# Rescheduling the hand-over from the direct products to the Strassen-style jobs in the up stages, with scratch buffers moved

A Trainium2 kernel in raw Bass, reviewed for correctness before it was run.

## The reference

~~~python
import jax, jax.numpy as jnp
from jax import lax
import numpy as np
D_MODEL = 1024
BATCH = 1
SEQ = 512
DEPTH = 1
DEC_BATCH = 1
DEC_SEQ = 32
PAST_LEN = 128
CHUNK = 64
WINDOW = 128
WIN_CHUNKS = WINDOW // CHUNK
BAND = (WIN_CHUNKS + 1) * CHUNK
D_MIX = D_MODEL
HEAD_DIM = 64
N_HEADS = 8
N_KV_HEADS = 2
GQA_GROUP = N_HEADS // N_KV_HEADS
D_ATTN = N_HEADS * HEAD_DIM
D_KV = N_KV_HEADS * HEAD_DIM
D_CONV = D_MIX - D_ATTN
CONV_WIDTH = 3
D_FF = 2816
D_PLE = 256
RMS_EPS = 1e-6
ATTN_SCALE = HEAD_DIM ** -0.5
Q_END = D_ATTN
K_END = Q_END + D_KV
V_END = K_END + D_KV
B_END = V_END + D_CONV
C_END = B_END + D_CONV
D_IN = C_END + D_CONV
kernel_name = 'hymba_swa_sink_shortconv_macaron_ple_step'
def rms_norm(x, g):
    x32 = x.astype(jnp.float32)
    y = x32 * lax.rsqrt(jnp.mean(x32 * x32, axis=-1, keepdims=True) + RMS_EPS)
    return (y * g.astype(jnp.float32)).astype(x.dtype)
def swiglu_ffn(x, w_gate_up, w_down):
    g, u = jnp.split(x @ w_gate_up, 2, axis=-1)
    return (jax.nn.silu(g) * u) @ w_down
def sink_softmax(scores, sinks):
    s = sinks.astype(jnp.float32).reshape(N_KV_HEADS, GQA_GROUP)[:, :, None, None]
    m = jnp.maximum(jnp.max(scores, axis=-1, keepdims=True), s)
    e = jnp.exp(scores - m)
    return e / (jnp.sum(e, axis=-1, keepdims=True) + jnp.exp(s - m))
def window_attention_prompt(q, k, v, sinks):
    b, s = q.shape[:2]
    n_c = s // CHUNK
    qc = q.reshape(b, n_c, CHUNK, N_KV_HEADS, GQA_GROUP, HEAD_DIM)
    def band(t):
        tc = t.reshape(b, n_c, CHUNK, N_KV_HEADS, HEAD_DIM)
        tp = jnp.pad(tc, ((0, 0), (WIN_CHUNKS, 0), (0, 0), (0, 0), (0, 0)))
        return jnp.concatenate([tp[:, j:j + n_c] for j in range(WIN_CHUNKS + 1)], axis=2)
    kb, vb = band(k), band(v)
    key_chunk = jnp.arange(n_c)[:, None] - WIN_CHUNKS + (jnp.arange(BAND) // CHUNK)[None, :]
    valid = (key_chunk >= 0)[None, :, None, None, None, :]
    scores = jnp.einsum('bcqkgd,bcskd->bckgqs', qc, kb, preferred_element_type=jnp.float32) * ATTN_SCALE
    scores = jnp.where(valid, scores, -jnp.inf)
    probs = sink_softmax(scores, sinks).astype(vb.dtype)
    out = jnp.einsum('bckgqs,bcskd->bcqkgd', probs, vb)
    return out.reshape(b, s, D_ATTN), k[:, -WINDOW:], v[:, -WINDOW:]
def window_attention_sample(q, k, v, sinks, k_cache, v_cache):
    b, t = q.shape[:2]
    qg = q.reshape(b, t, N_KV_HEADS, GQA_GROUP, HEAD_DIM)
    kk = jnp.concatenate([k_cache.astype(k.dtype), k], axis=1)
    vv = jnp.concatenate([v_cache.astype(v.dtype), v], axis=1)
    scores = jnp.einsum('bqkgd,bskd->bkgqs', qg, kk, preferred_element_type=jnp.float32) * ATTN_SCALE
    probs = sink_softmax(scores, sinks).astype(vv.dtype)
    out = jnp.einsum('bkgqs,bskd->bqkgd', probs, vv)
    return out.reshape(b, t, D_ATTN), kk[:, -WINDOW:], vv[:, -WINDOW:]
def gated_short_conv(b_gate, c_gate, xv, conv_prev, conv_w):
    cin = c_gate * xv
    padded = jnp.concatenate([conv_prev.astype(cin.dtype), cin], axis=1)
    t = cin.shape[1]
    conv = padded[:, 0:t] * conv_w[0]
    for j in range(1, CONV_WIDTH):
        conv = conv + padded[:, j:j + t] * conv_w[j]
    return b_gate * conv, padded[:, -(CONV_WIDTH - 1):]
def encoder_layer(x, p, attend, conv_prev,
                  norm_ffn1_pre, w_ffn1_gate_up, w_ffn1_down, norm_ffn1_post,
                  norm_mix_pre, w_in, conv_w, attn_sinks, norm_attn_out, norm_conv_out, w_out, norm_mix_post,
                  norm_ffn2_pre, w_ffn2_gate_up, w_ffn2_down, norm_ffn2_post,
                  norm_ple_pre, w_ple_gate, w_ple_proj, norm_ple_post):
    r = x + 0.5 * rms_norm(swiglu_ffn(rms_norm(x, norm_ffn1_pre), w_ffn1_gate_up, w_ffn1_down), norm_ffn1_post)
    z = rms_norm(r, norm_mix_pre) @ w_in
    b, t = z.shape[:2]
    q = z[..., :Q_END].reshape(b, t, N_HEADS, HEAD_DIM)
    k = z[..., Q_END:K_END].reshape(b, t, N_KV_HEADS, HEAD_DIM)
    v = z[..., K_END:V_END].reshape(b, t, N_KV_HEADS, HEAD_DIM)
    attn_out, k_state, v_state = attend(q, k, v, attn_sinks)
    conv_out, conv_state = gated_short_conv(z[..., V_END:B_END], z[..., B_END:C_END], z[..., C_END:], conv_prev, conv_w)
    mixed = jnp.concatenate([rms_norm(attn_out, norm_attn_out), rms_norm(conv_out, norm_conv_out)], axis=-1) @ w_out
    r = r + rms_norm(mixed, norm_mix_post)
    r = r + 0.5 * rms_norm(swiglu_ffn(rms_norm(r, norm_ffn2_pre), w_ffn2_gate_up, w_ffn2_down), norm_ffn2_post)
    gate = jax.nn.sigmoid(rms_norm(r, norm_ple_pre) @ w_ple_gate)
    r = r + rms_norm(gate * (p @ w_ple_proj), norm_ple_post)
    return r, k_state, v_state, conv_state
def setup_inputs(seed: int = 0) -> dict:
    key = jax.random.key(seed)
    ks = iter(jax.random.split(key, 40))
    nrm = lambda shape, scale=1.0: jax.random.normal(next(ks), shape, jnp.float32) * scale
    gain = lambda dim: 1.0 + nrm((DEPTH, dim), 0.01)
    return {
        'x_prompt': nrm((BATCH, SEQ, D_MODEL)),
        'x_sample': nrm((DEC_BATCH, DEC_SEQ, D_MODEL)),
        'cache_attn_k': nrm((DEPTH, DEC_BATCH, WINDOW, N_KV_HEADS, HEAD_DIM)),
        'cache_attn_v': nrm((DEPTH, DEC_BATCH, WINDOW, N_KV_HEADS, HEAD_DIM)),
        'cache_conv': nrm((DEPTH, DEC_BATCH, CONV_WIDTH - 1, D_CONV)),
        'p_prompt': nrm((DEPTH, BATCH, SEQ, D_PLE)),
        'p_sample': nrm((DEPTH, DEC_BATCH, DEC_SEQ, D_PLE)),
        'norm_ffn1_pre': gain(D_MODEL),
        'w_ffn1_gate_up': nrm((DEPTH, D_MODEL, 2 * D_FF), D_MODEL ** -0.5),
        'w_ffn1_down': nrm((DEPTH, D_FF, D_MODEL), D_FF ** -0.5),
        'norm_ffn1_post': gain(D_MODEL),
        'norm_mix_pre': gain(D_MODEL),
        'w_in': nrm((DEPTH, D_MODEL, D_IN), D_MODEL ** -0.5),
        'conv_w': nrm((DEPTH, CONV_WIDTH, D_CONV), CONV_WIDTH ** -0.5),
        'attn_sinks': nrm((DEPTH, N_HEADS), 0.5),
        'norm_attn_out': gain(D_ATTN),
        'norm_conv_out': gain(D_CONV),
        'w_out': nrm((DEPTH, D_MIX, D_MODEL), D_MIX ** -0.5),
        'norm_mix_post': gain(D_MODEL),
        'norm_ffn2_pre': gain(D_MODEL),
        'w_ffn2_gate_up': nrm((DEPTH, D_MODEL, 2 * D_FF), D_MODEL ** -0.5),
        'w_ffn2_down': nrm((DEPTH, D_FF, D_MODEL), D_FF ** -0.5),
        'norm_ffn2_post': gain(D_MODEL),
        'norm_ple_pre': gain(D_MODEL),
        'w_ple_gate': nrm((DEPTH, D_MODEL, D_MODEL), D_MODEL ** -0.5),
        'w_ple_proj': nrm((DEPTH, D_PLE, D_MODEL), D_PLE ** -0.5),
        'norm_ple_post': gain(D_MODEL),
    }
def reference(x_prompt, x_sample, cache_attn_k, cache_attn_v, cache_conv, p_prompt, p_sample,
              norm_ffn1_pre, w_ffn1_gate_up, w_ffn1_down, norm_ffn1_post,
              norm_mix_pre, w_in, conv_w, attn_sinks, norm_attn_out, norm_conv_out, w_out, norm_mix_post,
              norm_ffn2_pre, w_ffn2_gate_up, w_ffn2_down, norm_ffn2_post,
              norm_ple_pre, w_ple_gate, w_ple_proj, norm_ple_post):
    hp, hs = x_prompt, x_sample
    kp_list, vp_list, cp_list, ksm_list, vsm_list, csm_list = [], [], [], [], [], []
    for i in range(DEPTH):
        w = (norm_ffn1_pre[i], w_ffn1_gate_up[i], w_ffn1_down[i], norm_ffn1_post[i],
             norm_mix_pre[i], w_in[i], conv_w[i], attn_sinks[i], norm_attn_out[i], norm_conv_out[i], w_out[i],
             norm_mix_post[i], norm_ffn2_pre[i], w_ffn2_gate_up[i], w_ffn2_down[i], norm_ffn2_post[i],
             norm_ple_pre[i], w_ple_gate[i], w_ple_proj[i], norm_ple_post[i])
        conv_zero = jnp.zeros((hp.shape[0], CONV_WIDTH - 1, D_CONV), hp.dtype)
        hp, kp, vp, cp = encoder_layer(hp, p_prompt[i], window_attention_prompt, conv_zero, *w)
        attend_sample = lambda q, k, v, s, ck=cache_attn_k[i], cv=cache_attn_v[i]: window_attention_sample(q, k, v, s, ck, cv)
        hs, ksm, vsm, csm = encoder_layer(hs, p_sample[i], attend_sample, cache_conv[i], *w)
        kp_list.append(kp); vp_list.append(vp); cp_list.append(cp)
        ksm_list.append(ksm); vsm_list.append(vsm); csm_list.append(csm)
    new_k_prompt = jnp.stack(kp_list)
    new_v_prompt = jnp.stack(vp_list)
    new_conv_prompt = jnp.stack(cp_list)
    new_k_sample = jnp.stack(ksm_list)
    new_v_sample = jnp.stack(vsm_list)
    new_conv_sample = jnp.stack(csm_list)
    return (hp, hs, new_k_prompt, new_v_prompt, new_conv_prompt, new_k_sample, new_v_sample, new_conv_sample)
_drawn_inputs = setup_inputs
def setup_inputs(seed=0):
    import zlib
    import numpy as np
    out = dict(_drawn_inputs(seed))
    spreads = {}
    factors = {'norm_ffn1_pre': 5.996,
     'norm_ffn1_post': 8.0,
     'norm_mix_pre': 3.765,
     'attn_sinks': 64.0,
     'norm_attn_out': 198.06,
     'norm_conv_out': 198.196,
     'norm_mix_post': 46.658,
     'norm_ffn2_pre': 197.291,
     'norm_ffn2_post': 200.0,
     'norm_ple_pre': 171.639,
     'norm_ple_post': 200.0,
     'cache_conv': 4.669}
    for name, (base, spread) in spreads.items():
        noise = np.random.default_rng([zlib.crc32(name.encode()), seed]).standard_normal(out[name].shape)
        drawn = base * np.exp(spread * noise) if base else spread * noise
        out[name] = __import__('jax').numpy.asarray(drawn.astype(out[name].dtype))
    for name, factor in factors.items():
        out[name] = (out[name] * factor).astype(out[name].dtype)
    return out
~~~

## The kernel before

This version passed the check below.

Parts that the change does not touch are left out, as marked.

~~~python
from contextlib import ExitStack
import concourse.bass as bass
from concourse import mybir
F32 = mybir.dt.float32
F32R = mybir.dt.float32r
ALU = mybir.AluOpType
ACT = mybir.ActivationFunctionType
AX_X = mybir.AxisListType.X
P = 128
SLOTS = 4
MAXK = 11
A, B = 0, 1
def encoder_layer(nc, t):
    SEQ, D = t["x_prompt"].shape[1:]
    DEC = t["x_sample"].shape[1]
    T = SEQ + DEC
    HT = T // 2
    KD = D // P
    FF = t["w_ffn1_down"].shape[1]
    KF = FF // P
    WINDOW = t["cache_attn_k"].shape[2]
    KP = t["p_prompt"].shape[3] // P
    DA = t["norm_attn_out"].shape[1]
    KA = DA // P
    CHUNK, DH = 64, 64
    SCALE = DH ** -0.5
    EPS = 1e-6
    NCH = SEQ // CHUNK
    TB = SEQ - HT
    XT = SEQ // P + 1
    VE = DA + 2 * P
    assert KF == 2 * MAXK and KD + KP <= MAXK and WINDOW == P and D == 2 * DA and KD == 8 and KA == 4
    MIX = ["k", "v", "q0", "q1", "q2", "q3", "c0", "x0", "c1", "x1", "b0", "b1",
           "c2", "x2", "c3", "x3", "b2", "b3"]
    NCL = 4
    NJ = KF - NCL
    STAGES = [("up1", 2 * KF, 4 * NCL, KD), ("down1", 0, 2 * KD, 0), ("mix", len(MIX), 2 * len(MIX), KD),
              ("out", KD, 2 * KD, KD), ("up2", 2 * KF, 4 * NCL, KD), ("down2", 0, 2 * KD, 0),
              ("ple", KD, 4 * KD, KD + KP)]
    C0, U0, stage_of, width_of, loads_of = {}, {}, [], [], []
# ... lines 41 to 48 left out
    NCHUNK = chunks
    DOWN_GROUPS = KD // 2
    LEAD = 3
    slot_of = [(c + (2 if c >= C0["mix"] + MIX.index("b2") else 0)) % SLOTS for c in range(NCHUNK)]
    for c in [*range(C0["mix"], C0["mix"] + 12), *range(C0["ple"], NCHUNK)]:
        slot_of[c] = (0, 3, 1, 2)[slot_of[c]]
# ... lines 55 to 59 left out
    def job_of(c):
        j = c - C0[stage_of[c]]
        return j // 2 - NCL if stage_of[c][:2] == "up" and j >= 2 * NCL else None
    split_no = []
    for c in range(NCHUNK):
        split_no.append((split_no[-1] if c else 0) + (job_of(c) is None))
    HK, CT, NP = KD, KF - 2 * KD, KD // 2
    WIDE = [(p, i) for p in (1, 2, 6, 7, 5, 4, 3) for i in range(NP)]
    PLAIN = [("even", i, h) for g in (0, 2) for h in (A, B) for i in (g, g + 1)] + \
            [("odd", i, h) for h in (A, B) for i in range(NP)]
    WEIGHTS_OF = [(p, i) for p in (1, 2, "even", 6, 7, 5, 4, "odd", 3) for i in range(NP)]
    NRING = 7 * NP
    QSUMS = [(kind, i) for i in range(NP) for kind in ("s0", "x")]
    TORDER = (1, 2, 6, 7, 5, 4, 3)
    PAIRS = [(i, h) for g in range(0, NCL, 2) for h in (0, 1) for i in range(g, min(g + 2, NCL))]
    SEVEN = [(j - late, p) for j in range(NJ)
# ... lines 76 to 87 left out
    BLOCK = {1: (0, 0), 2: (0, 1), 7: (1, 2), 5: (1, 3), 6: (2, 4), 3: (2, 5), 4: (3, 6)}
    TOKENS = {1: 0, 2: 1, 6: 2, 7: 3, 5: 4, 3: 5, 4: 6}
    B_ORDER = (1, 0, 2, 3, 4, 5, 6)
    SPLITS = ((0, 2), (2, 4), (4, 6), (6, 7))
# ... lines 92 to 98 left out
    CHAIN = [(None, "norm_ffn1_pre"), ("norm_ffn1_post", "norm_mix_pre"), ("norm_mix_post", "norm_ffn2_pre"),
             ("norm_ffn2_post", "norm_ple_pre"), ("norm_ple_post", None)]
    FFN = {"up1": 0, "down1": 0, "up2": 1, "down2": 1}
    SQ0 = {"start": 0, "down1": 16, "mix": 48, "out": 64, "down2": 96, "ple": 128}
    Y0 = {"down1": 0, "out": 2 * KD, "down2": 4 * KD}
    PAIR0 = {"up1": 0, "up2": 2 * NCL, "ple": 4 * NCL}
    AFTER_DOWN = {"mix": "down1", "ple": "down2"}
    SUM0 = {"start": 0, "down1": 2, "mix": 6, "out": 10, "down2": 14, "ple": 18}
    SUM_HALF = [A, B] + [A, A, B, B] + [A, A, B, B] + [A, B, A, B] + [A, A, B, B] + [A, B]
    SUMMED = [8, 16, 24, 32, 40, 48, 52, 62, 60, 64, 76, 80, 88, 96, 104, 112, 120, 128, 140, 144]
    PLE_UNITS = [(i, h) for g in (0, 2) for h in (A, B) for i in (g, g + 1)]
    TASKS = [(c, p) for p in range(2) for c in range(NCH)] + [("sample", 0)]
    NTASK = len(TASKS)
    MIX_ATTN0 = 10
    ctx = ExitStack()
    with ctx:
        def sb(name, shape, dt=F32):
            return ctx.enter_context(nc.sbuf_tensor(name, shape, dt))
        def sem(name):
            return ctx.enter_context(nc.semaphore(name))
        def at(offset, *shapes):
            with ExitStack() as o:
                if offset:
                    o.enter_context(nc.sbuf_tensor(f"before_{shapes[0][0]}", [P, offset // 4], F32))
                tiles = [o.enter_context(nc.sbuf_tensor(n, s, d)) for n, s, d in shapes]
# ... lines 124 to 135 left out
        TILE = T * 4
        RAW, WEIGHTS = 0, SLOTS * MAXK * P * 4
        X_LO = WEIGHTS + 2 * SLOTS * MAXK * P * 4
        X_HI_B = X_LO + KD * TILE
        LOWER = X_HI_B + 2 * TILE
        UPPER = LOWER + KF * TILE
        X_HI_A = UPPER + KF * TILE
        BLK = 4 * P
        JOB = 2 * 7 * BLK * 4
        raw = at(RAW, ("raw", [P, SLOTS, MAXK, P], F32))
        w_split = at(WEIGHTS, ("w_split", [P, SLOTS, 2, MAXK, P], F32R))
        x_lo = at(X_LO, ("x_lo", [P, KD, T], F32R))
        x_hi_b = at(X_HI_B, ("x_hi_b", [P, 2, T], F32R))
        x_hi_a = at(X_HI_A, ("x_hi_a", [P, KD - 2, T], F32R))
        h_raw = at(LOWER, ("h_raw", [P, KF, T], F32))
        h_lo = at(LOWER, ("h_lo", [P, KF, T], F32R))
        KIB = 1024
        QUADS_AT = (RAW, WEIGHTS + 12 * KIB, X_LO, WEIGHTS + JOB)
        quads = [at(a, (f"quad{q}", [P, NP, HK, P], F32)) for q, a in enumerate(QUADS_AT)]
        quads_lo = [at(a, (f"quad{q}_lo", [P, NP, HK, P], F32R)) for q, a in enumerate(QUADS_AT)]
        ring = at(WEIGHTS, ("ring", [P, 3, HK, P], F32R))
        sum_first, sum_last = at(X_LO + 16 * KIB, ("sum_first", [P, HK, P], F32)), at(RAW + 16 * KIB, ("sum_last", [P, HK, P], F32))
        sum_first_lo = at(X_LO + 16 * KIB, ("sum_first_lo", [P, HK, P], F32R))
        sum_last_lo = at(RAW + 16 * KIB, ("sum_last_lo", [P, HK, P], F32R))
        even_raw, even_lo = at(RAW + 16 * KIB, ("even_raw", [P, 2, CT, P], F32)), at(RAW + 16 * KIB, ("even_lo", [P, 2, CT, P], F32R))
        odd_raw, odd_lo = at(RAW, ("odd_raw", [P, 3, 2, CT, P], F32)), at(RAW, ("odd_lo", [P, 3, 2, CT, P], F32R))
        odd_last_raw = at(UPPER + 14 * TILE, ("odd_last_raw", [P, 2, CT, P], F32))
        odd_last_lo = at(UPPER + 14 * TILE, ("odd_last_lo", [P, 2, CT, P], F32R))
        last_hi = at(UPPER + 18 * TILE, ("last_hi", [P, 2, HK, P], F32R))
        th0, th1 = at(UPPER, ("th0", [P, HK, HT], F32R)), at(UPPER + 8 * TILE, ("th1", [P, HK, HT], F32R))
        ts2, ts2_lo = at(UPPER + 4 * TILE, ("ts2", [P, HK, HT], F32)), at(UPPER + 4 * TILE, ("ts2_lo", [P, HK, HT], F32R))
        ts3, ts3_lo = at(UPPER + 14 * TILE, ("ts3", [P, HK, HT], F32)), at(UPPER + 14 * TILE, ("ts3_lo", [P, HK, HT], F32R))
        ts4, ts4_lo = at(UPPER + 18 * TILE, ("ts4", [P, HK, HT], F32)), at(UPPER + 18 * TILE, ("ts4_lo", [P, HK, HT], F32R))
        rest_hi = at(X_HI_A, ("rest_hi", [P, CT, T], F32R))
        y_even_a = at(UPPER + 12 * TILE, ("y_even_a", [P, NP, HT], F32))
        y_odd_b = at(UPPER + 4 * TILE, ("y_odd_b", [P, NP, HT], F32))
        x_hi_up, x_lo_up = at(LOWER + 6 * TILE, ("x_hi_up", [P, KD, T], F32R), ("x_lo_up", [P, KD, T], F32R))
        w_early = [at(LOWER + 2 * TILE, ("w_early0", [P, 2, KD, P], F32R)),
                   at(UPPER + 8 * TILE, ("w_early1", [P, 2, KD, P], F32R)),
                   at(UPPER + 12 * TILE, ("w_early2", [P, 2, KD, P], F32R))]
        raw_up, s31 = at(RAW, ("raw_up", [P, SLOTS, KD, P], F32), ("s31", [P, 2, BLK], F32))
        x12 = at(RAW + SLOTS * KD * P * 4, ("x12", [P, 4, HT], F32))
        w_up, s24_first = at(WEIGHTS + JOB, ("w_up", [P, 3, 2, KD, P], F32R), ("s24_first", [P, 2, BLK], F32))
        odd_blocks, even_blocks, kept, s24_rest = at(
            WEIGHTS, ("odd_blocks", [P, 2, 7, BLK], F32R), ("even_blocks", [P, 2, 7, BLK], F32R),
            ("kept", [P, 4, HT], F32), ("s24_rest", [P, 2, BLK], F32))
        w_fourth = at(WEIGHTS + 16 * KIB, ("w_fourth", [P, 2, KD, P], F32R))
        w_up3 = at(WEIGHTS + 2 * JOB, ("w_up3", [P, 2, KD, P], F32R))
        t_hi, t_raw = at(UPPER, ("t_hi", [P, 7, 4, HT], F32R), ("t_raw", [P, 7, 4, HT], F32))
        t_lo = at(UPPER + 4 * 7 * HT * 4, ("t_lo", [P, 7, 4, HT], F32R))
        x_tok, g_rows = at(UPPER, ("x_tok", [P, XT, D], F32), ("g_rows", [nrows, P], F32))
        zq, cv, cinp, ac, zk, rs, den = at(
            LOWER, ("zq", [P, KA * T], F32), ("cv", [P, KA, T + 2], F32), ("cinp", [P, KA, T + 4], F32),
            ("ac", [P, KD, T], F32), ("zk", [P, T + WINDOW], F32), ("rs", [P, 2, 2], F32), ("den", [P, 2, 2], F32))
        m_lo = at(X_LO, ("m_lo", [P, KD, T], F32R))
        (m_hi, zv, v_band, v_mixed, probs, probs_t, k_cache, v_cache, k_new, k_own, v_own, conv_rows, conv_new, rmix, ssm,
         sinks, sink, nsink, mx, nm, se, es) = at(
             UPPER, ("m_hi", [P, KD, T], F32R), ("zv", [P, T], F32), ("v_band", [P, NCH - 1, P], F32), ("v_mixed", [P, NCH - 2, P], F32),
             ("probs", [P, 2, 2, 3 * CHUNK], F32), ("probs_t", [P, 2, 4, P], F32),
             ("k_cache", [P, P], F32), ("v_cache", [P, P], F32), ("k_new", [P, P], F32),
             ("k_own", [DEC, P], F32), ("v_own", [DEC, P], F32),
# ... lines 197 to 201 left out
        LATE = HT % P
# ... lines 203 to 206 left out
        bank = ctx.enter_context(nc.psum_tensor("bank", [P, 4, 512], F32))
        misc = ctx.enter_context(nc.psum_tensor("misc", [P, 4, 512], F32))
# ... lines 209 to 220 left out
        EARLY = range(C0["up2"], C0["up2"] + 3)
# ... lines 222 to 234 left out
        def job_blocks(j, part, first, last):
            return (odd_blocks if side(j) else even_blocks)[:, part, first:last, :]
        def job_raw(s, j):
            slot = slot_of[C0[s] + 2 * (NCL + j)]
            return raw_up[:, slot:slot + 2].rearrange("p s (b k) c -> p (s b) (k c)", b=2)
        def s24(j):
            return s24_rest if j else s24_first
        def split_source(s, j, n):
            return (job_raw(s, j)[:, 0:2], s31[:], s24(j)[:], job_raw(s, j)[:, 3:4])[n]
        p1_kept_at, u4_kept_at = kept[:, 0, :], kept[:, 1, :]
        def u2_kept_at(j):
            return kept[:, 2 + side(j), :]
        def gate_at(j):
            return (tG, ssq)[side(j)]
# ... lines 249 to 300 left out
        def y_mix(m, h):
            return y_out[:, m, h * HT:(h + 1) * HT]
        w_loaded = [sem(f"w_loaded{s}") for s in range(SLOTS)]
        hi_made, lo_made = sem("hi_made"), sem("lo_made")
        unit_done = sem("unit_done")
# ... lines 306 to 314 left out
        h_made = sem("h_made")
        x_scaled, t_made, t_hi_made, t_lo_made = sem("x_scaled"), sem("t_made"), sem("t_hi_made"), sem("t_lo_made")
        t2_added, t3_added, t4_added, t6_added = (sem(f"t{b}_added") for b in (2, 3, 4, 6))
        s31_made, s24_made = [sem("s31_made1"), sem("s31_made2")], [sem("s24_made1"), sem("s24_made2")]
        block_hi_made = [sem("block_hi_made1"), sem("block_hi_made2")]
# ... lines 320 to 348 left out
        MIX_UNITS = [(m, h) for g in range(0, len(MIX), 4) for h in (A, B)
                     for m in (("c3", "x3", "c2", "x2") if (g, h) == (12, B) else MIX[g:g + 4])]
        TASKS_A = NCH + (HT - 1) // CHUNK + 1
        OUT_SQUARES = [(kind, h, k) for kind, n in (("y", KD // 2), ("r", KD)) for h in (A, B) for k in range(n)]
        MIX_SQUARES = [(0, k) for k in range(KA)] + [(n, k) for n in (1, 3) for k in (0, 1)] + \
# ... lines 354 to 357 left out
        def tasks_of(v, step):
            n, other = divmod(v - MIX_ATTN0, 2)
            first = 2 * (n - step)
            if step == 2 and first + 1 >= NTASK - 2:
                return range(NTASK - 1, NTASK) if other and first == NTASK - 3 else \
                    range(first, first + 2) if not other and first == NTASK - 3 else ()
            return range(first, min(first + 2, NTASK)) if first >= 0 and not other else ()
        def behind_pair(d):
# ... lines 366 to 428 left out
        TOKEN_SUMS = [((0, 1), misc[:, 3, 0:2]), ((2, 3, 4), bank[:, 2:4, 0:1].rearrange("p b c -> p (b c)"))]
# ... lines 430 to 435 left out
        EDGE = HT % P
        X_TILES = [(P, P, 0), (P, P, P), (EDGE + DEC, EDGE, 2 * P), (P, P, HT), (SEQ - HT - P, SEQ - HT - P, HT + P)]
# ... lines 438 to 451 left out
        OWN_SUMS = (SUM0["out"] + 2, SUM0["down2"] + 3)
        SHARED = 4
# ... lines 454 to 575 left out
        def _(pool):
# ... lines 577 to 614 left out
            def token_adds(n):
                pool.wait_ge(t_made, 4 * n + 3)
                nc.gpsimd.dma_start(t_raw[:, 3], x12[:], accum_op=ALU.add).then_inc(t3_added, 16)
                pool.wait_ge(t_made, 4 * n + 4)
                nc.gpsimd.dma_start(t_raw[:, 4], t_raw[:, 0], accum_op=ALU.add).then_inc(t4_added, 16)
                pool.wait_ge(t3_added, 16 * (n + 1))
                nc.gpsimd.dma_start(t_raw[:, 2], t_raw[:, 3], accum_op=ALU.add).then_inc(t2_added, 16)
            def last_token_add(n):
# ... lines 623 to 667 left out
        def _(act):
            def split_hi(c, i=0):
                act.wait_ge(w_loaded[slot_of[c]], i * 16 + loaded_value(c))
                s, b = stage_of[c], before[c]
                if s in AFTER_DOWN and c < C0[s] + SLOTS:
                    act.wait_ge(product_done[FFN[AFTER_DOWN[s]]], (wide(4, NP - 1), wide(3, 1), wide(3, NP - 1), wide(4, NP - 1))[slot_of[c]])
                elif c in EARLY:
# ... lines 675 to 677 left out
                elif c - EARLY[0] in (4, 5, 6, 7):
                    act.wait_ge(unit_done, U0["up2"])
                elif b is not None:
                    semaphore, value, per = used(b)
                    act.wait_ge(semaphore, i * per + value)
# ... lines 683 to 697 left out
            def chain(ci, h, s, after={}, ks=range(KD)):
                for k in ks:
# ... lines 700 to 707 left out
                    if k in after:
                        after[k]()
            def up_gate(s, p):
                act.wait_ge(g_scaled, PAIR0[s] + p + 1)
                nc.scalar.activation(tG[:, p % 2, :], tG[:, p % 2, :], ACT.Silu).then_inc(gate_act, 1)
            def token_copies(n):
                for i, (dst, block, sign) in enumerate(((6, t_raw[:, 1], 1.0), (4, x12[:], -1.0),
                                                        (3, t_raw[:, 5], -1.0), (2, t_raw[:, 0], -1.0))):
                    act.wait_ge(x_scaled, 4 * n + i + 1)
                    nc.scalar.activation(t_raw[:, dst], block, ACT.Copy, scale=sign).then_inc(t_made, 1)
                    if dst == 6:
                        token_hi(n, 1)
            def token_hi(n, b):
                act.wait_ge(*((x_scaled, 4 * n + 4), (x_scaled, 4 * n + 1), (t2_added, 16 * (n + 1)), (t3_added, 16 * (n + 1)),
                              (t4_added, 16 * (n + 1)), (x_scaled, 4 * n + 3), (t6_added, 16 * (n + 1)))[b])
                nc.scalar.activation(t_hi[:, b], t_raw[:, b], ACT.Copy).then_inc(t_hi_made, 1)
            def block_hi(n, s, j, m):
                if m == 0:
                    c = C0[s] + 2 * (NCL + j)
                    act.wait_ge(w_loaded[slot_of[c]], loaded_value(c))
                if m == 1:
# ... lines 729 to 731 left out
                if j == 1:
                    act.wait_ge(unit_done, U0[s] + 4 * NCL)
                if j > 1:
                    act.wait_ge(product_done[n], nth(j - 2, (2, 5, 3, 4)[m]))
                nc.scalar.activation(job_blocks(j, 0, *SPLITS[m]), split_source(s, j, m), ACT.Copy)\
                    .then_inc(block_hi_made[n], 1)
            def keep_p1(n, j):
                act.wait_ge(product_done[n], nth(j, 1))
                if j:
# ... lines 741 to 787 left out
            def tokens_high(n, p):
                if p in (1, 2):
                    act.wait_ge(h_made, PAIR0[("up1", "up2")[n]] + 2 * NCL)
                    act.wait_ge(product_done[n], nth(NJ - 1, p + 1))
                else:
                    act.wait_ge(product_done[n], wide(TORDER[TORDER.index(p) - 2], NP - 1))
                if p in (1, 2, 3):
                    act.wait_ge(h_job_made[n], (HK if p == 1 else 2 * HK) - NCL)
                else:
                    act.wait_ge(tokens_summed, 5 * n + {6: 3, 7: 5, 5: 2, 4: 4}[p])
                nc.scalar.activation(tokens_hi(p), tokens_raw(p), ACT.Copy).then_inc(tokens_hi_made, 1)
            def rest_high(n, part):
                a, b = 2 * HK + part * 3, 2 * HK + part * 3 + 3
                act.wait_ge(product_done[n], len(SEVEN))
                act.wait_ge(h_job_made[n], b - NCL)
                nc.scalar.activation(rest_hi[:, part * 3:part * 3 + 3], h_raw[:, a:b], ACT.Copy).then_inc(rest_hi_made, 1)
            def copy_bank(n, p, i, dst, semaphore):
# ... lines 805 to 807 left out
                copy_bank(n, 1, i, y_down(2 * i, A), p1_copied)
            def u2_copy(n, i):
                copy_bank(n, 6, i, y_down(2 * i + 1, A), u2_copied)
            def u4_copy(n, i):
                copy_bank(n, 5, i, y_down(2 * i + 1, B), u4_copied)
            def even_b_copy(n, i):
                act.wait_ge(unit_done, plain(("down1", "down2")[n], "even", i, B))
                nc.scalar.activation(y_down(2 * i, B), other_bank(i), ACT.Copy).then_inc(even_b_copied, 1)
            def square_y(s, v):
                act.wait_ge(y_ready, Y0[s] + v + 1)
                square(y_down(2 * (v % NP) + (v // NP in (1, 2)), v // KD), SQ0[s] + v + (KD if v >= KD else 0)).then_inc(squared, 1)
            def jobs(n, s):
                for j in range(NJ - 1):
                    if j > 1:
                        keep_u4(n, j - 1)
                    block_hi(n, s, j + 1, 0)
                    keep_p1(n, j)
                    if not j:
                        keep_u2(n, j)
                    block_hi(n, s, j + 1, 1)
                    if j == 1:
                        keep_u2(n, j)
                    job_gate_a(n, j)
                    if j:
                        job_gate_b(n, j - 1)
                    if j > 1:
                        keep_u2(n, j)
                    if not j:
                        keep_u4(n, j)
                    block_hi(n, s, j + 1, 2)
                    block_hi(n, s, j + 1, 3)
                j = NJ - 1
                keep_u4(n, j - 1)
                keep_p1(n, j)
                tokens_high(n, 1)
                job_gate_a(n, j)
# ... lines 844 to 894 left out
            def second_half(c, step, i=0):
                for j in range(4):
                    split_hi(c + SLOTS + j, i)
                    if j == 1:
                        step(B, 0)
# ... lines 900 to 905 left out
            def up_stage(n, s, d, ci, s_b, n_pre):
                c0 = C0[s]
                chain(ci, B, s_b, {} if ci else {2: lambda: root(0, D)})
                up_gate(s, 0)
                up_gate(s, 1)
                if ci:
                    split_hi(c0 + 4)
                root(n_pre, D)
                if not ci:
                    split_hi(c0 + 4)
                split_hi(c0 + 5)
                up_gate(s, 2)
                up_gate(s, 3)
                split_hi(c0 + 6), split_hi(c0 + 7)
                token_copies(n)
                token_hi(n, 0)
                up_gate(s, 4)
                block_hi(n, s, 0, 0)
                up_gate(s, 5)
                block_hi(n, s, 0, 1)
                up_gate(s, 6)
                token_hi(n, 2)
                block_hi(n, s, 0, 2)
                token_hi(n, 3)
                block_hi(n, s, 0, 3)
                token_hi(n, 4)
                token_hi(n, 5)
                up_gate(s, 7)
                token_hi(n, 6)
                jobs(n, s)
            def down_stage(s, ci):
                c1, n0, with_p = C0["ple" if s == "down2" else "mix"], SUM0[s], s == "down2"
                wide_jobs(FFN[s], s)
                root(n0, D)
                chain(ci, A, SQ0[s] + KD, {2: lambda: split_hi(c1), 5: lambda: split_hi(c1 + 1)})
                for v in range(2 * NP, 3 * NP):
                    square_y(s, v)
                if with_p:
                    p_hi(0)
                split_hi(c1 + 2)
                square_y(s, 3 * NP)
                square_y(s, 3 * NP + 1)
                if with_p:
# ... lines 949 to 1025 left out
            for j in range(4):
                split_hi(c0 + SLOTS + j)
            act.wait_ge(turned_v, 1)
            first4, last4 = (b.rearrange("p (m c) -> p m c", m=4) for b in (bS, bT))
# ... lines 1030 to 1044 left out
            for v in range(MIX_ATTN0, len(MIX_UNITS)):
# ... lines 1046 to 1049 left out
                if v % 8 >= 4 and v < 32:
                    split_hi(c0 + SLOTS + 4 * (v // 8) + v % 4)
                if v == 26:
                    mix_squares(0, KA)
# ... lines 1054 to 1081 left out
            second_half(C0["out"], lambda h, j: (out_evacuate(0, h, 2 * j), out_evacuate(0, h, 2 * j + 1)))
            c1, squares = C0["out"] + 2 * SLOTS, SQ0["out"] + 8
            def highs(first, last):
                for k in range(first, last):
# ... lines 1086 to 1174 left out
        def _(dve):
# ... lines 1176 to 1197 left out
            def chain_lo(ci, h, ks=range(KD)):
                for k in ks:
                    dve.wait_ge(*hi_mark(ci, h, k))
                    nc.vector.scalar_tensor_tensor(x_low(ci, k, h), half(r, k, h), gain(CHAIN[ci][1], k),
                                                   x_high(ci, k, h).bitcast(F32), ALU.mult, ALU.subtract)\
                        .then_inc(x_ready, 1)
            def up_scale(s, p):
                u, by = U0[s] + 2 * p, rpre[:, PAIRS[p][1], :]
                if p > 1:
# ... lines 1207 to 1210 left out
                nc.vector.tensor_tensor(tU[:, p % 2, :], psum(u + 1), by, ALU.mult).then_inc(u_scaled, 1)
            def up_hidden(s, p):
                dve.wait_ge(gate_act, PAIR0[s] + p + 1)
                dve.wait_ge(u_scaled, PAIR0[s] + p + 1)
                nc.vector.tensor_tensor(half(h_raw, *PAIRS[p]), tG[:, p % 2, :], tU[:, p % 2, :], ALU.mult)\
                    .then_inc(h_made, 1)
            def up_pair(s, p):
                up_scale(s, p)
                up_hidden(s, p)
            def scaled_x(n, ci, *blocks):
                for dst, k0, h in blocks:
# ... lines 1222 to 1224 left out
                    i.then_inc(x_scaled, 1)
            B21, B11, B12, B22 = (t_raw[:, 1], 4, A), (t_raw[:, 0], 0, A), (x12, 0, B), (t_raw[:, 5], 4, B)
            def token_lo(n, b):
                dve.wait_ge(t_hi_made, 7 * n + B_ORDER.index(b) + 1)
                if b == 0:
                    dve.wait_ge(t4_added, 16 * (n + 1))
                if b == 2:
                    dve.wait_ge(t6_added, 16 * (n + 1))
                if b == 3:
                    dve.wait_ge(t2_added, 16 * (n + 1))
                nc.vector.tensor_tensor(t_lo[:, b], t_raw[:, b], t_hi[:, b].bitcast(F32), ALU.subtract)\
                    .then_inc(t_lo_made, 1)
            def first_sums(n, s, j):
                for c in (C0[s] + 2 * (NCL + j), C0[s] + 2 * (NCL + j) + 1):
                    dve.wait_ge(w_loaded[slot_of[c]], loaded_value(c))
                if j:
                    dve.wait_ge(s24_made[n], 2 * j)
                    dve.wait_ge(block_lo_made[n], 4 * j - 2)
                else:
                    dve.wait_ge(t_made, 4 * n + 2)
                    dve.wait_ge(t3_added, 16 * (n + 1))
                a = job_raw(s, j)
                nc.vector.tensor_tensor(s31[:], a[:, 0:4:3], a[:, 2:3].to_broadcast([P, 2, BLK]), ALU.add)\
                    .then_inc(s31_made[n], 1)
            def second_sums(n, s, j):
                a = job_raw(s, j)
                dve.wait_ge(s31_made[n], j + 1)
                dve.wait_ge(s24_made[n], 2 * j)
                nc.vector.tensor_tensor(s24(j)[:, 0, :], s31[:, 1, :], a[:, 0, :], ALU.add).then_inc(s24_made[n], 1)
                dve.wait_ge(s24_made[n], 2 * j + 1)
                nc.vector.tensor_tensor(s24(j)[:, 1, :], s24(j)[:, 0, :], a[:, 1, :], ALU.add).then_inc(s24_made[n], 1)
            def block_lo(n, s, j, m):
                dve.wait_ge(block_hi_made[n], 4 * j + m + 1)
                nc.vector.tensor_tensor(job_blocks(j, 1, *SPLITS[m]), split_source(s, j, m),
                                        job_blocks(j, 0, *SPLITS[m]).bitcast(F32), ALU.subtract)\
                    .then_inc(block_lo_made[n], 1)
            def job_c11(n, j):
                dve.wait_ge(product_done[n], nth(j, 2))
                dve.wait_ge(p1_kept[n], j + 1)
                if j > 1:
                    dve.wait_ge(h_job_made[n], j - 1)
                else:
                    dve.wait_ge(h_made, PAIR0[("up1", "up2")[n]] + 2 * NCL)
                nc.vector.tensor_tensor(gate_at(j)[:, 0, :], p2_bank, p1_kept_at, ALU.add).then_inc(gate_a_made[n], 1)
            def job_c22(n, j):
                dve.wait_ge(product_done[n], nth(j, 7))
                dve.wait_ge(u4_kept[n], j + 1)
                nc.vector.tensor_tensor(up_at(j)[:, 1, :], second_bank(j), u4_kept_at, ALU.subtract)\
                    .then_inc(up_b_made[n], 1)
            def job_c21(n, j):
                dve.wait_ge(product_done[n], nth(j, 4))
                dve.wait_ge(u2_kept[n], j + 1)
                nc.vector.tensor_tensor(up_at(j)[:, 0, :], second_bank(j), u2_kept_at(j), ALU.subtract)\
                    .then_inc(up_a_made[n], 1)
            def job_hidden(n, j):
                dve.wait_ge(gate_a_act[n], j + 1)
                dve.wait_ge(gate_b_act[n], j + 1)
                dve.wait_ge(up_a_made[n], j + 1)
                nc.vector.tensor_tensor(h_raw[:, NCL + j, :], gate_at(j)[:].rearrange("p h t -> p (h t)"),
                                        up_at(j)[:].rearrange("p h t -> p (h t)"), ALU.mult).then_inc(h_job_made[n], 1)
            def tokens_sum(n, i):
                if i < 2:
                    a, b = i * 4, i * 4 + 4
                    dve.wait_ge(h_made, PAIR0[("up1", "up2")[n]] + 2 * NCL)
                    dve.wait_ge(h_job_made[n], max(b - NCL, 1))
                    nc.vector.tensor_tensor(h_raw[:, a:b, HT:T], h_raw[:, a:b, 0:HT], h_raw[:, a:b, HT:T], ALU.subtract)\
                        .then_inc(tokens_summed, 1)
                if i == 2:
                    dve.wait_ge(product_done[n], nth(NJ - 1, 7))
                    dve.wait_ge(h_job_made[n], 2 * HK - NCL)
                    dve.wait_ge(tokens_summed, 5 * n + 2)
                    nc.vector.scalar_tensor_tensor(tokens_raw(6), tokens_raw(5), -1.0, tokens_raw(3), ALU.mult, ALU.subtract)\
# ... lines 1297 to 1323 left out
                a0, a2, a3 = (quad(quads, q, i) for q in (0, 2, 3))
                if kind == "s0":
                    dve.wait_ge(pair_in[i], 32 * (n + 1))
                    dve.wait_ge(quad_in[2], 16 * NP * (n + 1))
                    dst, x, y = a0, a0, a2
                if kind == "x":
                    dve.wait_ge(quad_summed, qsum_no(n, "s0", i))
                    if i:
                        dve.wait_ge(unit_done, plain(s, "even", i - 1 if i < 3 else 3, B))
                    dst, x, y = sum_x(i), a0, a3
                nc.vector.tensor_tensor(dst, x, y, ALU.add).then_inc(quad_summed, 1)
            def jobs(n, s):
                for j in range(NJ - 1):
                    if j > 1:
                        job_c22(n, j - 1)
                    if not j:
                        block_lo(n, s, j + 1, 0)
                    first_sums(n, s, j + 1)
                    if j:
                        block_lo(n, s, j + 1, 0)
                    else:
                        second_sums(n, s, j + 1)
                    job_c11(n, j)
                    if not j:
                        token_lo(n, 5)
                    block_lo(n, s, j + 1, 1)
                    if j:
                        job_c21(n, j - 1)
                        job_hidden(n, j - 1)
                    block_lo(n, s, j + 1, 2)
                    if not j:
                        token_lo(n, 6)
                        job_c22(n, j)
                    block_lo(n, s, j + 1, 3)
                    if j in (8, 10):
                        tokens_sum(n, (j - 8) // 2)
                j = NJ - 1
                job_c22(n, j - 1)
                job_c11(n, j)
                tokens_low(n, 1)
# ... lines 1364 to 1444 left out
            def second_half(c, step=None, i=0):
                for j in range(4):
                    split_lo(c + SLOTS + j, i)
                    if step and j == 1:
                        step(B, 0)
                if step:
                    step(B, 1)
            def up_stage(n, s, d, ci, y, n_pre):
                c0 = C0[s]
                if ci:
                    chain_r(ci, B, y, n_pre - 2, {3: lambda: (chain_lo(ci, A), invert(n_pre - 1, rpre[:, A, :]),
                                                              up_scale(s, 0)), 4: lambda: up_scale(s, 1)})
                    scaled_x(n, ci, B21)
                    chain_lo(ci, B)
                    up_hidden(s, 0)
                else:
                    up_scale(s, 0)
                    chain_lo(ci, B, range(0, 2))
                    up_scale(s, 1)
                    up_hidden(s, 0), up_hidden(s, 1)
                    chain_lo(ci, B, range(2, KD))
                    scaled_x(n, ci, B21)
                invert(n_pre, rpre[:, B, :])
                if ci:
                    split_lo(c0 + 4)
                    up_scale(s, 2)
                    up_hidden(s, 1)
                else:
                    up_scale(s, 2)
                    split_lo(c0 + 4)
                up_scale(s, 3)
                split_lo(c0 + 5)
                up_hidden(s, 2), up_hidden(s, 3)
                split_lo(c0 + 6), split_lo(c0 + 7)
                if not ci:
                    rest_of_gains()
                scaled_x(n, ci, B12, B22, B11)
                up_pair(s, 4)
                up_pair(s, 5)
                token_lo(n, 1)
                first_sums(n, s, 0)
                token_lo(n, 0)
                up_pair(s, 6)
                block_lo(n, s, 0, 0)
                block_lo(n, s, 0, 1)
                block_lo(n, s, 0, 2)
                token_lo(n, 2)
                token_lo(n, 3)
                up_pair(s, 7)
                token_lo(n, 4)
                block_lo(n, s, 0, 3)
                jobs(n, s)
            def p_lo(n):
                dve.wait_ge(p_hi_made, n + 1)
                for (dst, src), (hi, _) in zip(p_parts(pT_lo, n), p_parts(pT_hi, n)):
                    i = nc.vector.tensor_tensor(dst, src, hi.bitcast(F32), ALU.subtract)
                i.then_inc(p_ready, 1)
            def down_stage(s, ci):
                n, c1, with_p = FFN[s], C0["ple" if s == "down2" else "mix"], s == "down2"
                wide_jobs(n, s)
                odd_b(n, s, 0)
                chain_r(ci, A, y_down, SUM0[s], {0: lambda: odd_b(n, s, 1), 2: lambda: odd_b(n, s, 2), 5: lambda: odd_b(n, s, 3)})
                split_lo(c1)
                even_b(n, s, 0)
                chain_lo(ci, A, range(0, 2))
                even_b(n, s, 1)
# ... lines 1511 to 1517 left out
                split_lo(c1 + 2)
                if not with_p:
                    split_lo(c1 + 3)
                chain_lo(ci, A, range(5 if with_p else 6, 6))
# ... lines 1522 to 1778 left out
        def _(pe):
# ... lines 1780 to 1874 left out
            def seven(n, s):
                for j, p in SEVEN:
                    split, place = BLOCK[p]
                    pe.wait_ge(block_lo_made[n], 4 * j + split + 1)
                    if p == 1 and j == 0:
                        pe.wait_ge(u_scaled, PAIR0[s] + 2 * NCL - 1)
                    if p == 7 and j == 0:
                        pe.wait_ge(u_scaled, PAIR0[s] + 2 * NCL)
                    if p == 1 and j > 1:
                        pe.wait_ge(gate_b_act[n], j - 1)
# ... lines 1885 to 2011 left out
            def turn_x(i):
# ... lines 2013 to 2019 left out
                tr.then_inc(x_turned, 1)
            def first_sums():
                pe.wait_ge(r_loaded, 5)
                pe.wait_ge(r_loaded_act, 5)
# ... lines 2024 to 2269 left out
_INS = ["x_prompt", "x_sample", "cache_attn_k", "cache_attn_v", "cache_conv", "p_prompt", "p_sample",
# ... lines 2271 to 2274 left out
def kernel(**inputs):
# ... lines 2276 to 2280 left out
    for name in _INS:
        a = np.ascontiguousarray(inputs[name])
        arrays[name] = a
        tensors[name] = nc.dram_tensor(name, a.shape, mybir.dt.from_np(a.dtype), kind="ExternalInput").ap()
# ... lines 2285 to 2288 left out
    for name, shape in outs:
        tensors[name] = nc.dram_tensor(name, shape, F32, kind="ExternalOutput").ap()
# ... lines 2291 to 2294 left out
~~~

## The change

The change starts the seven-product jobs of the up stages sooner, while the last direct gate/up pairs are still finishing. `x12` gets a home separate from `s31`, so `first_sums` for job 0 no longer waits for the token copies and the DMA add. `s24_rest` leaves the area behind `kept`, so job 1's sums can be made before the last direct weights are released. The ACT and DVE orders are then rearranged: job 0's blocks, `keep_p1(n, 0)` and `block_hi(n, s, 1, 0)` come earlier, and the last `up_hidden` moves behind `job_c11`.

~~~diff
--- before.py
+++ after.py
@@ -173,13 +173,13 @@
         w_early = [at(LOWER + 2 * TILE, ("w_early0", [P, 2, KD, P], F32R)),
                    at(UPPER + 8 * TILE, ("w_early1", [P, 2, KD, P], F32R)),
                    at(UPPER + 12 * TILE, ("w_early2", [P, 2, KD, P], F32R))]
         raw_up, s31 = at(RAW, ("raw_up", [P, SLOTS, KD, P], F32), ("s31", [P, 2, BLK], F32))
-        x12 = at(RAW + SLOTS * KD * P * 4, ("x12", [P, 4, HT], F32))
+        x12, s24_rest = at(X_LO, ("x12", [P, 4, HT], F32), ("s24_rest", [P, 2, BLK], F32))
         w_up, s24_first = at(WEIGHTS + JOB, ("w_up", [P, 3, 2, KD, P], F32R), ("s24_first", [P, 2, BLK], F32))
-        odd_blocks, even_blocks, kept, s24_rest = at(
+        odd_blocks, even_blocks, kept = at(
             WEIGHTS, ("odd_blocks", [P, 2, 7, BLK], F32R), ("even_blocks", [P, 2, 7, BLK], F32R),
-            ("kept", [P, 4, HT], F32), ("s24_rest", [P, 2, BLK], F32))
+            ("kept", [P, 4, HT], F32))
         w_fourth = at(WEIGHTS + 16 * KIB, ("w_fourth", [P, 2, KD, P], F32R))
         w_up3 = at(WEIGHTS + 2 * JOB, ("w_up3", [P, 2, KD, P], F32R))
         t_hi, t_raw = at(UPPER, ("t_hi", [P, 7, 4, HT], F32R), ("t_raw", [P, 7, 4, HT], F32))
         t_lo = at(UPPER + 4 * 7 * HT * 4, ("t_lo", [P, 7, 4, HT], F32R))
@@ -819,11 +819,12 @@
             def jobs(n, s):
                 for j in range(NJ - 1):
                     if j > 1:
                         keep_u4(n, j - 1)
-                    block_hi(n, s, j + 1, 0)
-                    keep_p1(n, j)
-                    if not j:
+                    if j:
+                        block_hi(n, s, j + 1, 0)
+                        keep_p1(n, j)
+                    else:
                         keep_u2(n, j)
                     block_hi(n, s, j + 1, 1)
                     if j == 1:
                         keep_u2(n, j)
@@ -917,20 +918,22 @@
                 up_gate(s, 2)
                 up_gate(s, 3)
                 split_hi(c0 + 6), split_hi(c0 + 7)
                 token_copies(n)
+                up_gate(s, 4)
                 token_hi(n, 0)
-                up_gate(s, 4)
                 block_hi(n, s, 0, 0)
                 up_gate(s, 5)
                 block_hi(n, s, 0, 1)
                 up_gate(s, 6)
+                block_hi(n, s, 0, 2)
+                block_hi(n, s, 0, 3)
                 token_hi(n, 2)
-                block_hi(n, s, 0, 2)
                 token_hi(n, 3)
-                block_hi(n, s, 0, 3)
                 token_hi(n, 4)
                 token_hi(n, 5)
+                keep_p1(n, 0)
+                block_hi(n, s, 1, 0)
                 up_gate(s, 7)
                 token_hi(n, 6)
                 jobs(n, s)
             def down_stage(s, ci):
@@ -1239,11 +1242,8 @@
                     dve.wait_ge(w_loaded[slot_of[c]], loaded_value(c))
                 if j:
                     dve.wait_ge(s24_made[n], 2 * j)
                     dve.wait_ge(block_lo_made[n], 4 * j - 2)
-                else:
-                    dve.wait_ge(t_made, 4 * n + 2)
-                    dve.wait_ge(t3_added, 16 * (n + 1))
                 a = job_raw(s, j)
                 nc.vector.tensor_tensor(s31[:], a[:, 0:4:3], a[:, 2:3].to_broadcast([P, 2, BLK]), ALU.add)\
                     .then_inc(s31_made[n], 1)
             def second_sums(n, s, j):
@@ -1262,9 +1262,9 @@
                 dve.wait_ge(product_done[n], nth(j, 2))
                 dve.wait_ge(p1_kept[n], j + 1)
                 if j > 1:
                     dve.wait_ge(h_job_made[n], j - 1)
-                else:
+                if j == 1:
                     dve.wait_ge(h_made, PAIR0[("up1", "up2")[n]] + 2 * NCL)
                 nc.vector.tensor_tensor(gate_at(j)[:, 0, :], p2_bank, p1_kept_at, ALU.add).then_inc(gate_a_made[n], 1)
             def job_c22(n, j):
                 dve.wait_ge(product_done[n], nth(j, 7))
@@ -1335,17 +1335,14 @@
             def jobs(n, s):
                 for j in range(NJ - 1):
                     if j > 1:
                         job_c22(n, j - 1)
-                    if not j:
-                        block_lo(n, s, j + 1, 0)
-                    first_sums(n, s, j + 1)
                     if j:
-                        block_lo(n, s, j + 1, 0)
-                    else:
-                        second_sums(n, s, j + 1)
+                        first_sums(n, s, j + 1)
+                    block_lo(n, s, j + 1, 0)
                     job_c11(n, j)
                     if not j:
+                        up_hidden(s, 2 * NCL - 1)
                         token_lo(n, 5)
                     block_lo(n, s, j + 1, 1)
                     if j:
                         job_c21(n, j - 1)
@@ -1478,22 +1475,26 @@
                 split_lo(c0 + 6), split_lo(c0 + 7)
                 if not ci:
                     rest_of_gains()
                 scaled_x(n, ci, B12, B22, B11)
-                up_pair(s, 4)
-                up_pair(s, 5)
+                up_scale(s, 4)
+                first_sums(n, s, 0)
+                up_hidden(s, 4)
+                up_scale(s, 5)
                 token_lo(n, 1)
-                first_sums(n, s, 0)
+                up_hidden(s, 5)
+                block_lo(n, s, 0, 0)
+                block_lo(n, s, 0, 1)
                 token_lo(n, 0)
                 up_pair(s, 6)
-                block_lo(n, s, 0, 0)
-                block_lo(n, s, 0, 1)
                 block_lo(n, s, 0, 2)
+                block_lo(n, s, 0, 3)
+                first_sums(n, s, 1)
+                second_sums(n, s, 1)
                 token_lo(n, 2)
+                up_scale(s, 7)
                 token_lo(n, 3)
-                up_pair(s, 7)
                 token_lo(n, 4)
-                block_lo(n, s, 0, 3)
                 jobs(n, s)
             def p_lo(n):
                 dve.wait_ge(p_hi_made, n + 1)
                 for (dst, src), (hi, _) in zip(p_parts(pT_lo, n), p_parts(pT_hi, n)):
~~~

## The check

The check is the build for the chip, then a run in the instruction-level simulator with its race detector on. The run must end, and the outputs must be finite and agree with the reference within bounds. The ways it can end:

A. it passes
B. a data race: two accesses to the same memory (SBUF, PSUM or DRAM) that nothing orders, a PSUM bank conflict among them
C. a semaphore race: a wait that different increments can meet, or an increment or clear that is not ordered with a wait and can change what the wait sees
D. deadlock or hang: instructions wait on each other for ever, whether the build finds the cycle, the simulator stops, or the run times out
E. NaN or inf turns up in an output or on the way
F. wrong values: finite, but they differ from the reference by more than the check allows
G. a read of memory that was never written or still holds another tile's data, or an access out of bounds
H. the build refuses the kernel: no space, an operand or instruction that the hardware rules do not allow, or a check of the builder such as low-precision accumulation
I. the chip stops the program with an error

## The review, before the run

The riskiest part is the new placement, `x12, s24_rest = at(X_LO, ...)`, so the byte map per partition comes first.

**Addresses.**
- `WEIGHTS` = 4·11·128·4 = 22528.
- `X_LO` = 22528 + 45056 = 67584.
- `JOB` = 2·7·512·4 = 28672.
- `x12` is 4·272·4 = 4352 bytes: 67584–71936.
- `s24_rest` is 4096 bytes: 71936–76032.

**What else lives there in an up stage.** `x_lo` itself appears to be idle, because the up stages have `x_lo_up` in LOWER. The job buffers, however, run past the end of `w_split`.
- `w_up` at `WEIGHTS + JOB` starts at 51200 with 8192 bytes per slot. `w_up[:, 2]` is therefore 67584–75776, starting exactly at `X_LO`.
- `s24_first` follows at 75776–79872. The last 256 bytes of `s24_rest` overlap it.
- `even_blocks` is 51200–79872. Its low part starts at 65536, so low blocks 1 to 5 (67584–77824) cover both new buffers.

The old places avoided this. `x12` shared only `s31`'s bytes in RAW, and `s24_rest` sat behind `kept` at 84224–88320.

**x12 against the direct weights.** Chunks `c0+4` to `c0+7` appear to use the three `w_up` slots and `w_up3`; the helper that maps them is not shown. DVE finishes `split_lo(c0 + 6), split_lo(c0 + 7)`. It then runs `scaled_x(n, ci, B12, B22, B11)`, which writes `x12` over the chunk just split into slot 2. PE reads that slot in two of units 8–15, the second group of `PAIRS`. DVE's furthest wait on PE by then is in `up_scale(s, 3)`, which covers about unit 8 of 16. Nothing shown makes the `x12` write wait for the later units, and PE's wait on the split comes before the write. The write and the weight reads are unordered, and the weights would also be wrong.

**s24_rest against the same slot.** `second_sums(n, s, 1)` now runs before `up_scale(s, 7)`, with waits only on `s31_made` and `s24_made`. Units 14 and 15 may still be reading `w_up[:, 2]`.

**s24_rest against even_blocks.** This does not depend on the chunk map. Job 1 uses the even side: `block_hi` waits for all units only at `j == 1`. `block_lo(n, s, 1, 1)` writes low blocks 2–3, 69632–73728, over the first row of `s24_rest`. ACT's `block_hi(n, s, 1, 2)` reads that row and does not wait for `block_lo_made`. `block_lo(n, s, 1, 2)` then subtracts in a buffer partly under its own output. The same happens for every even-side job.

**Checked and found sound.**
- `s31` for job 0 no longer shares bytes with `x12`, so dropping the waits on `t_made` and `t3_added` is sound for `s31` itself.
- `first_sums(n, s, 1)` waits for `s24_made` 2 and `block_lo_made` 2, which cover job 0's readers of `s31`.
- `keep_p1(n, 0)` needs product 1, which needs `u_scaled` 7 from `up_scale(s, 6)`, earlier on DVE. `block_lo` 0 and tokens 1 and 0 also come earlier. No cycle is visible.
- `up_gate(s, 7)` needs `up_scale(s, 7)`, which DVE reaches without needing `block_hi(n, s, 1, 0)`.
- `job_c11` for job 0 uses `ssq`, not `tG`. Dropping its `h_made` wait fits `gate_at`, and job 1 keeps the wait.
- Counts of `block_hi_made`, `block_lo_made`, `p1_kept` and `h_made` per stage are unchanged; the calls only move.
- Shapes and dtypes are unchanged, and the aliased layout still ends at the same top, so space is not the issue.

The place that deserves least trust is `at(X_LO, ...)` for `x12` and `s24_rest`. If the race detector missed it, the outputs should still be wrong.

Chances: A 6%, B 80%, C 2%, D 3%, E 1%, F 6%, G 1%, H 1%, I 0%.

Forecast: B.

## The result

The version failed with a data race.

~~~text
RaceCondition: Single-core race (core 0)
WRITE(x12) without proper synchronization with prior op READ(w_up) which is PE instruction #305, but this WRITE is only synchronized with PE instructions through #256.
Prior Instruction I-6364 :  PE Matmult wait:S[g_scaled]>=4 out=[dt.float32@bank_set+1024:[[2048, 128], [1, 272]]] in=[dt.float32r@x_hi_up_set:[[4352, 128], [1, 272]], dt.float32r@w_up_set+4096:[[6144, 128], [1, 128]]] start_tensor_calc=True stop_tensor_calc=False tile_size=(128, 128) tile_position=(0, 0) 
Current Instruction I-3450 : DVE TensorScalarPtr wait:S[g_made]>=4 out=[dt.float32@x12_set:[[1088, 128], [1, 272]]] in=[dt.float32@r_set+272:[[4352, 128], [1, 272]], dt.float32@gT_set:[[92, 128], [1, 1]], dt.float32@rpre_set+272:[[544, 128], [1, 272]]] op0=AluOpType.mult reverse0=False op1=AluOpType.mult reverse1=False apply_transpose=False is_tensor_scalar_addr=False is_scalar_tensor_tensor=True is_tensor_tensor_scan=False negate_second_output=False 
~~~

## The repair

A later version passed the same check. Against the failing version:

~~~diff
--- before.py
+++ after.py
@@ -168,23 +168,23 @@
         ts4, ts4_lo = at(UPPER + 18 * TILE, ("ts4", [P, HK, HT], F32)), at(UPPER + 18 * TILE, ("ts4_lo", [P, HK, HT], F32R))
         rest_hi = at(X_HI_A, ("rest_hi", [P, CT, T], F32R))
         y_even_a = at(UPPER + 12 * TILE, ("y_even_a", [P, NP, HT], F32))
         y_odd_b = at(UPPER + 4 * TILE, ("y_odd_b", [P, NP, HT], F32))
         x_hi_up, x_lo_up = at(LOWER + 6 * TILE, ("x_hi_up", [P, KD, T], F32R), ("x_lo_up", [P, KD, T], F32R))
         w_early = [at(LOWER + 2 * TILE, ("w_early0", [P, 2, KD, P], F32R)),
                    at(UPPER + 8 * TILE, ("w_early1", [P, 2, KD, P], F32R)),
                    at(UPPER + 12 * TILE, ("w_early2", [P, 2, KD, P], F32R))]
         raw_up, s31 = at(RAW, ("raw_up", [P, SLOTS, KD, P], F32), ("s31", [P, 2, BLK], F32))
-        x12, s24_rest = at(X_LO, ("x12", [P, 4, HT], F32), ("s24_rest", [P, 2, BLK], F32))
+        x12, s24_second = at(LOWER + NCL * TILE, ("x12", [P, 4, HT], F32)), at(LOWER + NCL * TILE, ("s24_second", [P, 2, BLK], F32))
         w_up, s24_first = at(WEIGHTS + JOB, ("w_up", [P, 3, 2, KD, P], F32R), ("s24_first", [P, 2, BLK], F32))
-        odd_blocks, even_blocks, kept = at(
+        odd_blocks, even_blocks, kept, s24_rest = at(
             WEIGHTS, ("odd_blocks", [P, 2, 7, BLK], F32R), ("even_blocks", [P, 2, 7, BLK], F32R),
-            ("kept", [P, 4, HT], F32))
+            ("kept", [P, 4, HT], F32), ("s24_rest", [P, 2, BLK], F32))
         w_fourth = at(WEIGHTS + 16 * KIB, ("w_fourth", [P, 2, KD, P], F32R))
         w_up3 = at(WEIGHTS + 2 * JOB, ("w_up3", [P, 2, KD, P], F32R))
         t_hi, t_raw = at(UPPER, ("t_hi", [P, 7, 4, HT], F32R), ("t_raw", [P, 7, 4, HT], F32))
         t_lo = at(UPPER + 4 * 7 * HT * 4, ("t_lo", [P, 7, 4, HT], F32R))
         x_tok, g_rows = at(UPPER, ("x_tok", [P, XT, D], F32), ("g_rows", [nrows, P], F32))
         zq, cv, cinp, ac, zk, rs, den = at(
             LOWER, ("zq", [P, KA * T], F32), ("cv", [P, KA, T + 2], F32), ("cinp", [P, KA, T + 4], F32),
             ("ac", [P, KD, T], F32), ("zk", [P, T + WINDOW], F32), ("rs", [P, 2, 2], F32), ("den", [P, 2, 2], F32))
         m_lo = at(X_LO, ("m_lo", [P, KD, T], F32R))
@@ -232,19 +232,19 @@
             return t[:, k, h * HT:(h + 1) * HT]
         def x_low(ci, k, h):
             return (x_lo_up if ci in (0, 2) else x_lo)[:, k, h * HT:(h + 1) * HT]
         def job_blocks(j, part, first, last):
             return (odd_blocks if side(j) else even_blocks)[:, part, first:last, :]
         def job_raw(s, j):
             slot = slot_of[C0[s] + 2 * (NCL + j)]
             return raw_up[:, slot:slot + 2].rearrange("p s (b k) c -> p (s b) (k c)", b=2)
         def s24(j):
-            return s24_rest if j else s24_first
+            return s24_rest if j > 1 else s24_second if j else s24_first
         def split_source(s, j, n):
             return (job_raw(s, j)[:, 0:2], s31[:], s24(j)[:], job_raw(s, j)[:, 3:4])[n]
         p1_kept_at, u4_kept_at = kept[:, 0, :], kept[:, 1, :]
         def u2_kept_at(j):
             return kept[:, 2 + side(j), :]
         def gate_at(j):
             return (tG, ssq)[side(j)]
         def up_at(j):
             return (tU, sq)[side(j)]
@@ -1242,18 +1242,20 @@
                     dve.wait_ge(w_loaded[slot_of[c]], loaded_value(c))
                 if j:
                     dve.wait_ge(s24_made[n], 2 * j)
                     dve.wait_ge(block_lo_made[n], 4 * j - 2)
                 a = job_raw(s, j)
                 nc.vector.tensor_tensor(s31[:], a[:, 0:4:3], a[:, 2:3].to_broadcast([P, 2, BLK]), ALU.add)\
                     .then_inc(s31_made[n], 1)
             def second_sums(n, s, j):
                 a = job_raw(s, j)
+                dve.wait_ge(t_made, 4 * n + 2)
+                dve.wait_ge(t3_added, 16 * (n + 1))
                 dve.wait_ge(s31_made[n], j + 1)
                 dve.wait_ge(s24_made[n], 2 * j)
                 nc.vector.tensor_tensor(s24(j)[:, 0, :], s31[:, 1, :], a[:, 0, :], ALU.add).then_inc(s24_made[n], 1)
                 dve.wait_ge(s24_made[n], 2 * j + 1)
                 nc.vector.tensor_tensor(s24(j)[:, 1, :], s24(j)[:, 0, :], a[:, 1, :], ALU.add).then_inc(s24_made[n], 1)
             def block_lo(n, s, j, m):
                 dve.wait_ge(block_hi_made[n], 4 * j + m + 1)
                 nc.vector.tensor_tensor(job_blocks(j, 1, *SPLITS[m]), split_source(s, j, m),
                                         job_blocks(j, 0, *SPLITS[m]).bitcast(F32), ALU.subtract)\
~~~

## Which parts matter

Each of these was run through the same check:

- only the part of the repair at lines 177 to 181 (from `x12, s24_rest = at(X_LO, ("x12", [P, 4, HT], F32), ("s24_rest", [P, 2,`) of the failing version: failed with a data race ("RaceCondition: Single-core race (core 0) / WRITE(s24_rest) without proper synchronization with prior op READ(w_up3) which is PE instruction #439, but this WRITE is only synchronized with PE instructions through #400. / Prior Instruction I-6504 :  PE Matmult out=[dt.float32@bank_set+1536:[[2048, 128], [1, 272]]] in=[dt.float32r@x_hi_up_set+2448:[[4352, 128], [1, 272]], dt.float32r@w_up3_set+1536:[[2048, 128], [1, 128]]] start_tensor_calc=False stop_tensor_calc=False tile_size=(128, 128) tile_position=(0, 0) ")
- only the part of the repair at lines 1251 to 1251 (from `dve.wait_ge(s31_made[n], j + 1)`) of the failing version: failed with a data race, as before
- the repair without its part at lines 241 to 241 (from `return s24_rest if j else s24_first`) of the failing version: failed with a data race ("RaceCondition: Single-core race (core 0) / WRITE(s24_rest) without proper synchronization with prior op READ(w_up3) which is PE instruction #439, but this WRITE is only synchronized with PE instructions through #400. / Prior Instruction I-6508 :  PE Matmult out=[dt.float32@bank_set+1536:[[2048, 128], [1, 272]]] in=[dt.float32r@x_hi_up_set+2448:[[4352, 128], [1, 272]], dt.float32r@w_up3_set+1536:[[2048, 128], [1, 128]]] start_tensor_calc=False stop_tensor_calc=False tile_size=(128, 128) tile_position=(0, 0) ")
- the repair without its part at lines 1251 to 1251 (from `dve.wait_ge(s31_made[n], j + 1)`) of the failing version: passed the check

## Why

The fault is the new address in `x12, s24_rest = at(X_LO, ("x12", [P, 4, HT], F32), ("s24_rest", [P, 2, BLK], F32))`. In an up stage those bytes already hold direct weights.

**Addresses, per partition.**
- `WEIGHTS` is 22528 and `JOB` is 28672, so `w_up` starts at 51200.
- A `w_up` slot is 2·8·128·4 = 8192 bytes, so slot 2 is 67584–75776.
- `X_LO` is 22528 + 45056 = 67584, so `x12` is 67584–71936. It covers all of slot 2's high part and the first 256 bytes of its low part.

**The message.**
- The read is `w_up_set+4096`. At 2048 elements a slot, that is slot 2, high part, k = 0, the byte where `x12` begins.
- The write takes `r_set+272`, which is k = 0 of half B. It is the first row of `B12` in `scaled_x(n, ci, B12, B22, B11)`.
- The wait `g_scaled>=4` places it in the first up stage.

**The order.** DVE's furthest PE result before `scaled_x` comes from `up_scale(s, 3)`, on units 6 and 7. That matches "through #256". Instruction #305 is the 49th after #256, and 24 matmuls per unit make it the first of unit 10. Bank 2, half A and `g_scaled>=4` all fit unit 10, the gate product of pair 5. The PE unit loop is left out, so 24 per unit is an inference from these numbers. Nothing makes DVE wait for units 10 and later before it writes `x12`.

A wait at that place looks impossible. By the same bank pattern, unit 14 reads slot 2 again. It would need `g_scaled` 6, which DVE makes only in `up_scale(s, 5)`, after `scaled_x`.

**A second conflict lies behind the first.** The change also moves `second_sums(n, s, 1)` ahead of `up_scale(s, 7)`. With only the placement part of the repair, `x12` is no longer reported. Instead `s24_rest`, back behind `kept` at 84224–88320, races with `w_up3` at 79872–88064. The read at `w_up3_set+1536` is bytes 86016–86528. #439 falls in unit 15 (425–448), while #400 is the end of unit 13, the last one `up_scale(s, 6)` covers. So the old place of `s24_rest` is also unusable for job 1 under the new order.

**What cures it.** Two parts together:
- `x12` and a new `s24_second` go to `LOWER + NCL * TILE`. Rows 4 and 5 of `h_raw` are 4352 bytes, ending where `x_hi_up` begins.
- `return s24_rest if j > 1 else s24_second if j else s24_first` sends job 1's sums there.

The repair without the second part fails on `w_up3`. The repair without the two new waits passes. So these two parts suffice for the check, and they cure the fault, because the bytes no longer coincide with live weights.

**What does not matter to the check.** The waits on `t_made` and `t3_added` in `second_sums` alone leave the first failure in place, and the repair passes without them. They guard `x12`'s readers, because `s24_second` now shares `x12`'s bytes. ACT's copy is ordered anyway: `token_copies(n)` precedes `block_hi(n, s, 0, 0)` on ACT, and `block_lo(n, s, 0, 0)` waits for that. For the DMA read of `x12`, `token_lo(n, 0)`, earlier on DVE, waits for `t4_added`, whose DMA the Pool queue issues after that read; whether this is why the run without the `t3_added` wait raises no report is not settled.

The overlap of `s24_rest` at `X_LO` with `even_blocks` was never reached by a run. The repair removes it too.

## On a chip

Yes, it would do harm: DVE would overwrite split gate weights in `w_up` slot 2 that PE still has to read, so products of units 10 and 14 could use `x12` data as weights and the hidden activations would be silently wrong. This rests on the addresses and order in the code and on the Trainium skill's architecture page, which says engines run in parallel and are ordered only by semaphores; no chip run is shown.

## The review in hindsight

The review chose the right letter and named the pair in the message, `x12` against `w_up[:, 2]`. The deciding step was the byte map: "`w_up[:, 2]` is therefore 67584–75776, starting exactly at `X_LO`". The second was noting that `up_scale(s, 3)` is DVE's furthest look at PE, which the message's #256 bears out.

Its gap is in the second buffer. "The old places avoided this" holds for the ranges the review had listed, but the old place of `s24_rest` was not set against `w_up3` and the new order. `w_up3 = at(WEIGHTS + 2 * JOB, ...)` covers 79872–88064 and so overlaps the old `s24_rest` at 84224–88320. With `second_sums(n, s, 1)` now before `up_scale(s, 7)`, that place races as well, as the run with only the placement part shows.

"Units 14 and 15 may still be reading `w_up[:, 2]`" is also too wide: the numbers of that run fit unit 15 reading `w_up3`.

## What to carry to other kernels

When a scratch buffer gets a new offset, write out the byte range of every view at that offset, including views that start lower and run past the end of the region they are named after. When work is moved earlier, redo this for buffers left at their old offsets: a place that was safe after the last direct product can hold live weights before it. For each overlap, find the last unit the writing engine has waited for and compare it with the last unit that reads. Where the writer must still do work that the reader needs, move the buffer instead of adding a wait.
